# A change to a kernel

A Trainium2 kernel in raw Bass. Each change is traced through the code before it is run; then its result is given, and at the end why.

## The inputs

From the reference program:

~~~python
D_MODEL = 1024
BATCH = 1
SEQ = 1024
DEPTH = 1
ATT_HEADS = 8
ATT_KV_HEADS = 2
ATT_GROUP = ATT_HEADS // ATT_KV_HEADS
ATT_HEAD_DIM = 64
WINDOW = 128
ATT_BLOCK = 128
ROPE_THETA = 500000.0
ROPE_DIM = ATT_HEAD_DIM // 4
DN_HEADS = 4
DN_KEY_DIM = 128
DN_VAL_DIM = 128
DN_CONV = 4
DN_CHUNK = 64
ATT_Q_W = ATT_HEADS * ATT_HEAD_DIM
ATT_KV_W = ATT_KV_HEADS * ATT_HEAD_DIM
DN_QK_W = DN_HEADS * DN_KEY_DIM
DN_V_W = DN_HEADS * DN_VAL_DIM
DN_QKV_W = 2 * DN_QK_W + DN_V_W
MIX_W = ATT_Q_W + DN_V_W
IN_W = ATT_Q_W + 2 * ATT_KV_W + DN_QKV_W + DN_V_W + 2 * DN_HEADS
IN_SPLITS = (ATT_Q_W,
             ATT_Q_W + ATT_KV_W,
             ATT_Q_W + 2 * ATT_KV_W,
             ATT_Q_W + 2 * ATT_KV_W + DN_QKV_W,
             ATT_Q_W + 2 * ATT_KV_W + DN_QKV_W + DN_V_W,
             ATT_Q_W + 2 * ATT_KV_W + DN_QKV_W + DN_V_W + DN_HEADS)
PEER_HEADS = 8
PEER_KEYS = 128
PEER_EXPERTS = PEER_KEYS * PEER_KEYS
PEER_QDIM = 256
PEER_HALF = PEER_QDIM // 2
def setup_inputs(seed: int = 0):
    key = jax.random.key(seed)
    ks = jax.random.split(key, 17)
    f32 = jnp.float32
    def nrm(k, shape, scale):
        return jax.random.normal(k, shape, f32) * scale
    def gain(k, shape):
        return 1.0 + 0.02 * jax.random.normal(k, shape, f32)
    return {
        'x': nrm(ks[0], (BATCH, SEQ, D_MODEL), 1.0),
        'norm1_w': gain(ks[1], (DEPTH, D_MODEL)),
        'w_in': nrm(ks[2], (DEPTH, D_MODEL, IN_W), D_MODEL ** -0.5),
        'att_q_norm': gain(ks[3], (DEPTH, ATT_HEAD_DIM)),
        'att_k_norm': gain(ks[4], (DEPTH, ATT_HEAD_DIM)),
        'att_sinks': nrm(ks[5], (DEPTH, ATT_HEADS), 0.5),
        'dn_conv_w': nrm(ks[6], (DEPTH, DN_CONV, DN_QKV_W), DN_CONV ** -0.5),
        'dn_A_log': jnp.log(jax.random.uniform(ks[7], (DEPTH, DN_HEADS), f32, 1.0, 16.0)),
        'dn_dt_bias': 1.0 + 0.1 * jax.random.normal(ks[8], (DEPTH, DN_HEADS), f32),
        'dn_out_norm': gain(ks[9], (DEPTH, DN_VAL_DIM)),
        'w_out': nrm(ks[10], (DEPTH, MIX_W, D_MODEL), MIX_W ** -0.5),
        'norm2_w': gain(ks[11], (DEPTH, D_MODEL)),
        'peer_w_query': nrm(ks[12], (DEPTH, D_MODEL, PEER_HEADS * PEER_QDIM), D_MODEL ** -0.5),
        'peer_sub_keys1': nrm(ks[13], (DEPTH, PEER_KEYS, PEER_HALF), PEER_HALF ** -0.5),
        'peer_sub_keys2': nrm(ks[14], (DEPTH, PEER_KEYS, PEER_HALF), PEER_HALF ** -0.5),
        'peer_expert_down': nrm(ks[15], (DEPTH, PEER_EXPERTS, D_MODEL), D_MODEL ** -0.5),
        'peer_expert_up': nrm(ks[16], (DEPTH, PEER_EXPERTS, D_MODEL), PEER_HEADS ** -0.5),
    }
def setup_inputs(seed=0):
    import zlib
    import numpy as np
    out = dict(_drawn_inputs(seed))
    spreads = {}
    factors = {'att_q_norm': 6.416,
     'att_k_norm': 6.986,
     'att_sinks': 200.0,
     'dn_dt_bias': 37.891,
     'dn_out_norm': 9.298,
     'dn_A_log': 4.795,
     'norm2_w': 9.699}
    for name, (base, spread) in spreads.items():
        noise = np.random.default_rng([zlib.crc32(name.encode()), seed]).standard_normal(out[name].shape)
        drawn = base * np.exp(spread * noise) if base else spread * noise
        out[name] = jnp.asarray(drawn.astype(out[name].dtype))
    for name, factor in factors.items():
        out[name] = (out[name] * factor).astype(out[name].dtype)
    return out
~~~

## The kernel

This version passes the check below. Parts that the changes do not touch are left out, as marked.

~~~python
from contextlib import ExitStack
import numpy as np
import concourse.bass as bass
from concourse import mybir
F32 = mybir.dt.float32
U32 = mybir.dt.uint32
ALU = mybir.AluOpType
ACT = mybir.ActivationFunctionType
AX = mybir.AxisListType
P = 128
SEQ, D = 1024, 1024
TILES, KT = SEQ // P, D // P
AH, KVH, HD, ROPE = 8, 2, 64, 16
DH, DK, CONV = 4, 128, 4
QK_W = (AH + KVH) * HD
DN0 = QK_W + KVH * HD
GATE0 = DN0 + 3 * DH * DK
BETA0 = GATE0 + DH * DK
# ... lines 19 to 25 stand in the diff
LEVELS = 7
RING = 8
# ... lines 28 to 30 left out
NW = 2
DIAGS = 16
# ... lines 33 to 35 left out
C_ID, C_ONE, C_TRI, C_LEV = 0, P, 2 * P, 3 * P
C_M0 = C_LEV + LEVELS * P
C_M1 = C_M0 + 2 * P
C_IOTA = C_M1 + 2 * P
C_EPS = C_IOTA + TOPK
# ... lines 41 to 57 stand in the diff
        def sem(name):
            return ctx.enter_context(nc.semaphore(name))
        def steps(name, n):
            return Steps(sem(name), n)
        down_ring = sb("down_ring", [P, RING, D])
        up_ring = sb("up_ring", [P, RING, D])
        wring = sb("wring", [P, NW, KT * CH])
# ... lines 65 to 67 left out
        xt = sb("xt", [P, D + ROPE])
        hT = sb("hT", [P, KT, P])
        proj = sb("proj", [P, IN_W])
# ... lines 71 to 73 left out
        bufA = sb("bufA", [P, 2048])
        bufB = sb("bufB", [P, 2048])
        st = sb("st", [P, 96])
        gs = sb("gs", [P, 24, DH])
        cin = sb("cin", [P, 12, CONV - 1 + P])
        ya = sb("ya", [P, 12, P])
        yb = sb("yb", [P, 12, P])
        state = sb("state", [P, DH, P])
        mix = sb("mix", [P, D])
# ... lines 83 to 101 left out
        W = ctx.enter_context(nc.psum_tensor("W", [P, 6, 512], F32))
# ... lines 103 to 106 left out
        eps = cst[:, C_EPS:C_EPS + 1]
        norm1 = col[:, K_N1:K_N1 + KT]
# ... lines 109 to 128 left out
        dec = proj[:, 0:512].rearrange("p (h i) -> p h i", h=DH)
        lm = proj[:, DN0:DN0 + 1024].rearrange("p (n h i) -> p n h i", n=2, h=DH)
        intra = proj[:, DN0 + 1024:DN0 + 1536].rearrange("p (h i) -> p h i", h=DH)
        sabf = mix[:, 0:256].rearrange("p (s m) -> p s m", s=2)
# ... lines 133 to 138 stand in the diff
            return ap.rearrange("p a b -> p (a b)")
        def over_last(ap, n):
            return ap.unsqueeze(2).broadcast_to([P, ap.shape[1], n])
# ... lines 142 to 144 left out
        x_in = sem("x_in")
        w_in = [sem(f"w_in{i}") for i in range(NW)]
        down_in = [sem(f"down_in{i}") for i in range(RING)]
# ... lines 148 to 157 stand in the diff
        GT = steps("gate_step", 21)
        SG = steps("silu_gate", 1)
        CO = steps("core_step", 18)
        LV = steps("level_step", 4 * LEVELS)
        LM = steps("level_mask", LEVELS)
        OU = steps("out_step", 9)
# ... lines 164 to 167 left out
        idx_ready = sem("idx_ready")
        handed = sem("handed")
        handed_late = sem("handed_late")
        down_free = sem("down_free")
        gelu_done = sem("gelu_done")
        wgt_done = sem("wgt_done")
        diag_done = sem("diag_done")
        up_free = sem("up_free")
        out_ready = sem("out_ready")
# ... lines 177 to 245 stand in the diff
            for reg in (tile_no, late_no, down_no, up_no):
                pool.reg_mov(reg, DIAGS - RING if reg is up_no else 0)
            def wait_next(sem_, reg):
                pool.reg_add(reg, reg, 1)
                pool.wait_ge(consts_in, 48)
                pool.wait_ge(sem_, reg)
# ... lines 252 to 261 left out
            def tile(last):
                for k in range(SLOTS):
                    if k + DOT_LEAD < SLOTS or not last:
                        down((k + DOT_LEAD) % SLOTS)
                    if k == HALF:
                        wait_next(handed_late, late_no)
                    wait_next(up_free, up_no)
# ... lines 269 to 273 left out
            tile(True)
        @block.tensor
# ... lines 276 to 308 stand in the diff
                last.then_inc(DN.sem, 1)
                pe.wait_ge(AT.sem, AT.upto(t, 8))
                transposes(bank(0), [flat(qk2[:, 2 * j:2 * j + 2, :]) for j in range(4)])
                pe.transpose(W[:, 1, 0:P], flat(qk2[:, AH:AH + KVH, :]), ident).then_inc(AT.sem, 1)
            def scores_seg(t):
                pe.wait_ge(AT.sem, AT.upto(t, 11))
# ... lines 315 to 321 left out
            def pv_seg(t):
# ... lines 323 to 335 left out
            def qk_norm_seg(t):
# ... lines 337 to 343 left out
            def decay_seg(t):
# ... lines 345 to 349 left out
                pe.matmul(W[:, 1, :], ones, flat(db), start=True, stop=True).then_inc(GT.sem, 1)
            def core_a(t):
                for hh in range(DH):
                    pe.matmul(bank(2)[:, hh, :], ya[:, 4 + hh, :], ya[:, 4 + hh, :], start=True, stop=True)
                for hh in range(DH):
                    last = pe.matmul(bank(3)[:, hh, :], ya[:, 4 + hh, :], ya[:, hh, :], start=True, stop=True)
                last.then_inc(CO.sem, 1)
# ... lines 357 to 363 stand in the diff
                for hh in range(DH):
                    last = pe.matmul(bank(0)[:, hh, :], ya[:, hh, :], state[:, hh, :], start=True, stop=True)
                last.then_inc(CO.sem, 1)
            def level(m):
                def seg(t):
                    pe.wait_ge(LM.sem, LM.upto(t, m + 1))
                    if m:
                        pe.wait_ge(LV.sem, LV.upto(t, 4 * m))
                    else:
                        pe.wait_ge(CO.sem, CO.upto(t, 4))
                    for hh in range(DH):
                        last = pe.matmul(bank(2)[:, hh, :], lm[:, m % 2, hh, :], inv[:, hh, :], start=True, stop=True)
                    last.then_inc(LV.sem, 1)
                    pe.wait_ge(LV.sem, LV.upto(t, 4 * m + 2))
                    for hh in range(DH):
                        last = pe.matmul(bank(4)[:, hh, :], yy[:, hh, :], invT[:, hh, :], start=True, stop=True)
                    if m < LEVELS - 1:
                        for hh in range(DH):
                            last = pe.matmul(bank(3)[:, hh, :], invT[:, hh, :], yy[:, hh, :], start=True, stop=True)
                    last.then_inc(LV.sem, 1)
# ... lines 384 to 395 left out
            def mix_seg(t):
                pe.wait_ge(CO.sem, CO.upto(t, 18))
                transposes(bank(0), [mix[:, P * j:P * j + P] for j in range(4)])
                transposes(bank(1), [mix[:, P * j:P * j + P] for j in range(4, 8)]).then_inc(OU.sem, 1)
# ... lines 400 to 406 stand in the diff
                transposes(bank(0), [h2[:, P * j:P * j + P] for j in range(4)])
                transposes(bank(1), [h2[:, P * j:P * j + P] for j in range(4, 8)]).then_inc(OU.sem, 1)
            def query(c):
# ... lines 410 to 421 stand in the diff
                                         for j in range(4)]).then_inc(QT.sem, 1)
                pe.wait_ge(QT.sem, QT.upto(t, 2 * c + 2))
                for j in range(4):
                    last = pe.matmul(W[:, 2 + c, P * j:P * j + P], bufB[:, CH * c + P * j:CH * c + P * j + P],
                                     keysT[:, j % 2, :], start=True, stop=True)
# ... lines 427 to 444 stand in the diff
                                         start=k == 0, stop=k == SLOTS - 1)
                    last.then_inc(up_free, 1)
            interleaved(pe, segments, slots)
        @block.scalar
        def _(act):
# ... lines 450 to 477 stand in the diff
                for g in range(3):
                    last = act.copy(cin[:, 4 * g:4 * g + 4, CONV - 1:], bank(2 + g))
                last.then_inc(DN.sem, 1)
                act.wait_ge(AT.sem, AT.upto(t, 9))
                act.copy(qT[:, :, :], bank(0)).then_inc(AT.sem, 1)
            def scores_seg(t):
                act.wait_ge(AT.sem, AT.upto(t, 16))
                for hh in range(AH):
                    act.activation(bufA[:, 256 * hh:256 * hh + 256], bufA[:, 256 * hh:256 * hh + 256], ACT.Exp,
                                   bias=st[:, 40 + hh:41 + hh], accum_out=st[:, 56 + hh:57 + hh])
                act.activation(st[:, 64:72], st[:, 48:56], ACT.Exp).then_inc(AT.sem, 1)
            def pv_seg(t):
# ... lines 490 to 493 left out
            def qk_norm_seg(t):
# ... lines 495 to 499 left out
                act.activation(yb[:, 0:8, :], W[:, 2:4, :].rearrange("p b (n i) -> p (b n) i", n=4), ACT.Sqrt,
                               bias=eps).then_inc(DN.sem, 1)
# ... lines 502 to 505 left out
            def decay_seg(t):
# ... lines 507 to 514 left out
            def none(t):
                pass
            def level(m):
                def seg(t):
                    act.wait_ge(LV.sem, LV.upto(t, 4 * m + 1))
                    act.copy(yy[:, :, :], bank(2)).then_inc(LV.sem, 1)
# ... lines 521 to 533 left out
            def norm2_seg(t):
                act.wait_ge(OU.sem, OU.upto(t, 3))
                act.activation(h, x2[:, :], ACT.Square, accum_out=st[:, 80:81]).then_inc(OU.sem, 1)
                act.wait_ge(OU.sem, OU.upto(t, 4))
                act.activation(st[:, 81:82], st[:, 80:81], ACT.Sqrt, bias=eps, scale=1.0 / D).then_inc(OU.sem, 1)
                act.wait_ge(OU.sem, OU.upto(t, 8))
                for g in range(2):
                    last = act.copy(hT[:, 4 * g:4 * g + 4, :], bank(g))
                last.then_inc(OU.sem, 1)
# ... lines 543 to 549 stand in the diff
                return seg
# ... lines 551 to 571 stand in the diff
        @block.vector
# ... lines 573 to 583 stand in the diff
            dve.memset(v2[:, :, :], 0.0).then_inc(cleared, 1)
            dve.memset(cin[:, :, :], 0.0).then_inc(cleared, 1)
# ... lines 586 to 588 left out
            dve.tensor_scalar(gs[:, 22, :], gs[:, 23, :], -1.0, None, ALU.mult).then_inc(negA.sem, 1)
            dve.wait_ge(negA.sem, 2)
            dve.wait_ge(cleared, 4)
            def norm1_seg(t):
                dve.wait_ge(N1.sem, N1.upto(t, 2))
                dve.reciprocal(st[:, 2:3], st[:, 1:2]).then_inc(N1.sem, 1)
                dve.wait_ge(N1.sem, N1.upto(t, 5))
                for g in range(2):
# ... lines 597 to 602 stand in the diff
                dve.wait_ge(AT.sem, AT.upto(t, 1))
                dve.tensor_reduce(st[:, 10:20], h[:, 0:QK_W].rearrange("p (n d) -> p n d", d=HD), AX.X,
                                  ALU.add).then_inc(AT.sem, 1)
                dve.wait_ge(AT.sem, AT.upto(t, 3))
                dve.reciprocal(st[:, 30:40], st[:, 20:30]).then_inc(AT.sem, 1)
                dve.wait_ge(AT.sem, AT.upto(t, 4))
                qk3 = qk.rearrange("p (n d) -> p n d", d=HD)
                dve.tensor_tensor(qk3, proj[:, 0:QK_W].rearrange("p (n d) -> p n d", d=HD),
                                  over_last(st[:, 30:40], HD), ALU.mult).then_inc(AT.sem, 1)
# ... lines 612 to 619 left out
                dve.wait_ge(AT.sem, AT.upto(t, 6))
# ... lines 621 to 625 left out
                last.then_inc(AT.sem, 1)
                dve.wait_ge(AT.sem, AT.upto(t, 7))
                dve.tensor_tensor(x12[:, :, 0, :], rope_c[:, :, 0, :], rope_s[:, :, 1, :], ALU.subtract)
# ... lines 629 to 635 stand in the diff
                dve.wait_ge(MV.sem, MV.upto(t, 1))
                dve.tensor_copy(v2[:, 1, :], proj[:, QK_W:QK_W + P])
# ... lines 638 to 644 stand in the diff
                    last = dve.scalar_tensor_tensor(
                        out=s3[:, 2 * b:2 * b + 2, :], in0=bank(2 + b, 2), scalar=HD ** -0.5,
                        in1=over_mid(cst[:, c0:c0 + 2 * P], 2), op0=ALU.mult, op1=ALU.add)
                last.then_inc(AT.sem, 1)
                dve.wait_ge(AT.sem, AT.upto(t, 13))
                dve.tensor_reduce(st[:, 72:80], s3, AX.X, ALU.max).then_inc(AT.sem, 1)
                dve.wait_ge(AT.sem, AT.upto(t, 14))
                dve.tensor_tensor(st[:, 72:80], st[:, 72:80], sinks, ALU.max).then_inc(AT.sem, 1)
                dve.wait_ge(AT.sem, AT.upto(t, 15))
# ... lines 654 to 659 left out
            def conv_seg(t):
# ... lines 661 to 669 left out
                for i in range(2, CONV + 1):
                    dve.wait_ge(DN.sem, DN.upto(t, 2 * i))
                    dve.tensor_tensor(ya[:, :, :], ya[:, :, :], yb[:, :, :], ALU.add).then_inc(DN.sem, 1)
# ... lines 673 to 678 stand in the diff
                                  over_last(st[:, 72:80], HD), ALU.mult).then_inc(PT.sem, 1)
            def qk_norm_seg(t):
                dve.wait_ge(DN.sem, DN.upto(t, 13))
                dve.reciprocal(yb[:, 0:8, :], yb[:, 0:8, :]).then_inc(DN.sem, 1)
# ... lines 683 to 685 left out
                dve.tensor_tensor(ya[:, 4:8, :], ya[:, 4:8, :], yb[:, 4:8, :], ALU.mult).then_inc(DN.sem, 1)
            def decay_seg(t):
# ... lines 688 to 733 left out
            def core_a(t):
# ... lines 735 to 751 left out
            def level(m):
                def seg(t):
                    if m < LEVELS - 1:
                        masked(t, m + 1).then_inc(LM.sem, 1)
                    dve.wait_ge(LV.sem, LV.upto(t, 4 * m + 3))
                    if m < LEVELS - 1:
                        dve.tensor_tensor(inv, inv, bank(3), ALU.subtract)
                    dve.tensor_tensor(invT, invT, bank(4), ALU.subtract).then_inc(LV.sem, 1)
                return seg
            def core_b(t):
# ... lines 762 to 766 left out
                dve.tensor_tensor(state[:, :, :], state[:, :, :], bank(4), ALU.add).then_inc(CO.sem, 1)
                dve.wait_ge(CO.sem, CO.upto(t, 12))
                dve.tensor_reduce(gs[:, 20, :], o_sq, AX.X, ALU.add).then_inc(CO.sem, 1)
                dve.wait_ge(CO.sem, CO.upto(t, 14))
                dve.reciprocal(gs[:, 20, :], gs[:, 21, :]).then_inc(CO.sem, 1)
                dve.wait_ge(CO.sem, CO.upto(t, 15))
                dve.tensor_tensor(o_dn, o_dn, over_last(gs[:, 20, :], P), ALU.mult).then_inc(CO.sem, 1)
                dve.wait_ge(CO.sem, CO.upto(t, 16))
                dve.tensor_tensor(o_dn, o_dn, over_mid(dn_w, DH), ALU.mult).then_inc(CO.sem, 1)
# ... lines 776 to 782 stand in the diff
                dve.reciprocal(st[:, 82:83], st[:, 81:82]).then_inc(OU.sem, 1)
                dve.wait_ge(OU.sem, OU.upto(t, 6))
                dve.scalar_tensor_tensor(out=h2[:, :], in0=x2[:, :], scalar=st[:, 82:83], in1=norm2,
                                         op0=ALU.mult, op1=ALU.mult).then_inc(OU.sem, 1)
            s_in = flat(W[:, 2:6, :]).rearrange("p (n k) -> p n k", k=NKEY)
            def top(c):
# ... lines 789 to 791 left out
                own = proj[:, 1024:2048].rearrange("p (s m k) -> p s m k", s=2, k=TOPK)
# ... lines 793 to 797 left out
                def seg(t):
                    def after(k):
                        wait_before_max(TK, t, 15 * c + k)
# ... lines 801 to 864 left out
                    dve.scalar_tensor_tensor(out=idx[:, mine], in0=pick[:, 0, mine], scalar=float(NKEY),
                                             in1=pick[:, 1, mine], op0=ALU.mult, op1=ALU.add).then_inc(TK.sem, 1)
                return seg
            def gate_seg(t):
# ... lines 869 to 871 left out
                dve.tensor_reduce(gsum[:, 0, :], gates[:, :, :], AX.X, ALU.add).then_inc(SM.sem, 1)
                dve.wait_ge(SM.sem, SM.upto(t, 3))
                dve.reciprocal(gsum[:, 1, :], gsum[:, 0, :]).then_inc(SM.sem, 1)
# ... lines 875 to 907 stand in the diff
            dve.sem_inc(down_free, RING)
            interleaved(dve, segments, slots, DOT_LEAD, hand, final)
def kernel(x, norm1_w, w_in, att_q_norm, att_k_norm, att_sinks, dn_conv_w, dn_A_log, dn_dt_bias, dn_out_norm,
# ... lines 911 to 920 left out
    consts = np.concatenate(
# ... lines 922 to 924 left out
    def chunks(w):
# ... lines 926 to 931 left out
    arrays = {
# ... lines 933 to 936 left out
        "rows": np.concatenate([np.tile(att_q_norm[0], AH), np.tile(att_k_norm[0], KVH), dn_dt_bias[0], dn_A_log[0],
# ... lines 938 to 943 left out
    nc = bacc.Bacc("TRN2", target_bir_lowering=False, num_devices=1)
    arrays = {n: np.ascontiguousarray(a) for n, a in arrays.items()}
# ... lines 946 to 951 stand in the diff
~~~

## The check

Each version is built for the chip and then run in the instruction-level simulator with its race detector on. The run must end, and the outputs must be finite and agree with the reference within bounds. A version can fail by a data race, a semaphore race, a deadlock, NaN or inf, wrong values, a read of memory that it has not written, or a refusal by the build. The simulator fills memory that was never written with NaN and refuses most reads of bytes that still belong to an earlier tile.

## Change 1, to the kernel above

~~~diff
--- before.py
+++ after.py
@@ -19,7 +19,6 @@
 IN_W = BETA0 + 2 * DH
 CH = 512
 N_IN, N_OUT, N_QRY = -(-IN_W // CH), D // CH, 4
-CHUNKS = N_IN + N_OUT + N_QRY
 PH, NKEY, TOPK = 8, 128, 16
 SLOTS = PH * TOPK
 EPS = 1e-6
@@ -41,17 +40,58 @@
 C_W = C_EPS + 1
 K_N1, K_CONV, K_KEYS = 0, KT, KT + CONV * 12
 K_W = K_KEYS + 2 * NKEY
-SEG_SLOTS = ([4, 2] + [4] * N_IN + [4, 6, 4, 4, 6, 4] + [2] * LEVELS + [4, 4, 2, 4, 4]
-             + [4] * N_QRY + [4, 8, 8, 2])
-assert sum(SEG_SLOTS) == SLOTS and all(n % 2 == 0 for n in SEG_SLOTS)
+OWN, BOTH, LOADED = "own", "both", "loaded"
+SEG_SLOTS = {
+    OWN: [4, 2] + [4] * N_IN + [4, 4, 4, 4, 4, 4] + [4, 2] * 3 + [4] + [4, 2, 2, 4, 4] + [4] * N_QRY + [4, 6, 6, 4],
+    BOTH: [4, 4, 2, 2] + [2, 2] * N_IN + [2, 4, 4, 4, 4, 4] + [2, 4] * 3 + [2] + [4, 2, 4, 4, 4]
+    + [4] * N_QRY + [4, 6, 4, 2],
+    LOADED: [2, 2, 4] + [4, 6, 6, 6, 6, 4] + [4] * LEVELS + [4, 4, 4, 6, 4] + [4] * N_QRY + [4, 8, 6, 4],
+}
+class Place:
+    def __init__(self, r, mul, add):
+        self.r, self.mul, self.add = r, mul, add
+    def times(self, n, k=0):
+        if self.r is None:
+            return self.add * n + k
+        return self.r * (self.mul * n) + (self.add * n + k)
+    def scaled(self, n, k):
+        return Place(self.r, self.mul * n, self.add * n + k)
+    def before(self):
+        return Place(self.r, self.mul, self.add - 1)
+    def after(self):
+        return Place(self.r, self.mul, self.add + 1)
+class Tile:
+    def __init__(self, r, kind):
+        if kind == OWN:
+            first = r == 0
+            self.number = Place(None, 0, 0 if first else TILES - 1)
+            self.round = Place(None, 0, r)
+            self.in_group, self.tail_group = (Place(None, 0, g) for g in ((0, 1) if first else (3 * r - 1, 3 * r)))
+            self.copied = Place(None, 0, 0 if first else 2 * N_IN * r - N_IN)
+        else:
+            self.number = r.scaled(2, -1 if kind == BOTH else 0)
+            self.round = r
+            self.in_group = r.scaled(3, -1)
+            self.tail_group = r.scaled(3, 0 if kind == BOTH else 1)
+            self.copied = r.scaled(2 * N_IN, -N_IN)
+        self.first = self.number.r is None and self.number.add == 0
+        self.kind = kind
 class Steps:
     def __init__(self, sem, n):
         self.sem, self.n = sem, n
     def upto(self, t, k):
-        return t * self.n + k
+        return t.number.times(self.n, k)
+class RoundSteps(Steps):
+    def __init__(self, sem, n, first=0):
+        self.sem, self.n, self.first = sem, n, first
+    def upto(self, t, k):
+        return t.round.times(self.n, k - self.first * self.n)
+GROUP = N_IN
+assert GROUP == N_OUT + N_QRY and GROUP % NW == 0 and TILES % 2 == 0
+ROUNDS = TILES // 2
 def chunk_cols(c):
     return min(CH, IN_W - c * CH) if c < N_IN else CH
-def build(nc, x_rope, weights, experts_down, experts_up, rows, cols, consts, out):
+def build(nc, x_rope, weights, experts_down, experts_up, rows, cols, consts, spill, out):
     with ExitStack() as ctx:
         def sb(name, shape, dt=F32):
             return ctx.enter_context(nc.sbuf_tensor(name, shape, dt))
@@ -133,6 +173,10 @@
         pick = mix[:, 256:512].rearrange("p (s m) -> p s m", s=2)
         i16f = mix[:, 512:768].rearrange("p (n k) -> p n k", k=TOPK)
         out_sb = mix
+        xb = bufB[:, 0:D]
+        hb = bufA[:, D:2 * D]
+        hbT = ya[:, 4:12, :]
+        staged = [bufB[:, CH * c:CH * c + CH] for c in range(4)] + [hb[:, CH * c:CH * c + CH] for c in range(2)]
         def bank(b, n=4):
             return W[:, b, :].rearrange("p (n i) -> p n i", n=n)
         def flat(ap):
@@ -148,10 +192,16 @@
         up_in = [sem(f"up_in{i}") for i in range(RING)]
         negA = steps("neg_exp_a", 2)
         cleared = sem("cleared")
-        N1 = steps("norm1_step", 6)
-        MM = steps("chunk_mm", CHUNKS)
+        xb_in = sem("xb_in")
+        spilled = sem("spilled")
+        proj_in = sem("proj_in")
+        N1 = RoundSteps(sem("norm1_step"), 6)
+        NB = RoundSteps(sem("norm1_next"), 6, 1)
+        chunk_used = sem("chunk_used")
+        FP = RoundSteps(sem("first_product"), N_IN, 1)
         MV = steps("window_moved", 1)
-        EV = steps("chunk_out", N_IN + N_QRY)
+        in_copied = sem("in_copied")
+        QC = steps("query_copied", N_QRY)
         AT = steps("att_step", 19)
         PT = steps("probs_t", 5)
         DN = steps("dn_step", 16)
@@ -177,69 +227,108 @@
         stored = sem("stored")
         block = ctx.enter_context(nc.Block())
         PER_RING = 16 * SLOTS // RING
-        PER_W = 16 * CHUNKS // NW
+        PER_GROUP = 16 * GROUP // NW
+        def is_first(t):
+            return t.r is None and t.add == 0
+        def wait_projected(eng, t):
+            if t.kind == LOADED:
+                eng.wait_ge(proj_in, t.round.times(16))
+            else:
+                eng.wait_ge(in_copied, t.copied.times(1, 2 * N_IN if t.kind == BOTH else N_IN))
         def interleaved(eng, segments, slots, lead=0, hand=lambda t: None, final=lambda u, t: None):
-            assert len(segments) == len(SEG_SLOTS)
-            for seg in segments:
-                seg(0)
-            hand(0)
-            slots(0, 0, lead)
-            final(None, 0)
-            with eng.Fori(1, TILES) as t:
-                k = lead
-                for seg, n in zip(segments, SEG_SLOTS):
+            def body(t):
+                u, k = t.number.before(), lead
+                assert len(segments[t.kind]) == len(SEG_SLOTS[t.kind]) and sum(SEG_SLOTS[t.kind]) == SLOTS
+                for seg, n in zip(segments[t.kind], SEG_SLOTS[t.kind]):
                     seg(t)
-                    slots(t - 1, min(k, SLOTS), min(k + n, SLOTS))
+                    slots(u, min(k, SLOTS), min(k + n, SLOTS))
                     k += n
-                hand(t)
-                slots(t, 0, lead)
-                final(t - 1, t)
-            slots(TILES - 1, lead, SLOTS)
-            final(TILES - 1, None)
+                hand(t.number)
+                slots(t.number, 0, lead)
+                final(u, t.number)
+            t0, last = Tile(0, OWN), Tile(ROUNDS, OWN)
+            for seg in segments[OWN]:
+                seg(t0)
+            hand(t0.number)
+            slots(t0.number, 0, lead)
+            final(None, t0.number)
+            with eng.Fori(0, ROUNDS - 1) as pair:
+                r = Place(pair, 1, 1)
+                body(Tile(r, BOTH))
+                body(Tile(r, LOADED))
+            body(last)
+            slots(last.number, lead, SLOTS)
+            final(last.number, None)
         @block.sync
         def _(sp):
             sp.dma_start(cst[:, :], consts).then_inc(consts_in, 16)
             sp.dma_start(row[:, :], rows.broadcast_to([P, R_W])).then_inc(consts_in, 16)
             sp.dma_start(col[:, :], cols).then_inc(consts_in, 16)
             counted = sp.alloc_register("counted")
-            def wait_apart(sem_, t, n, k):
-                if isinstance(t, int):
-                    sp.wait_ge(sem_, t * n + k)
+            def wait_apart(sem_, place, n, k):
+                if place.r is None:
+                    sp.wait_ge(sem_, place.times(n, k))
                     return
-                sp.reg_mul(counted, t, n)
-                sp.reg_add(counted, counted, k)
+                sp.reg_mul(counted, place.r, place.mul * n)
+                sp.reg_add(counted, counted, place.add * n + k)
                 sp.wait_ge(consts_in, 48)
                 sp.wait_ge(sem_, counted)
+            def tokens(place):
+                return slice(place.add * P, place.add * P + P) if place.r is None else bass.ds(place.times(P), P)
+            def load_group(group, first_chunk, chunks, wait=True):
+                for c in chunks:
+                    if wait:
+                        sp.wait_ge(chunk_used, group.times(GROUP, c - NW + 1))
+                    n = chunk_cols(first_chunk + c)
+                    sp.dma_start(wring[:, c % NW, 0:KT * n],
+                                 weights[first_chunk + c, :, 0:KT * n]).then_inc(w_in[c % NW], 16)
             def load_x(t):
-                tok = slice(t * P, t * P + P) if isinstance(t, int) else bass.ds(t * P, P)
-                sp.dma_start(xt[:, :], x_rope[tok, :]).then_inc(x_in, 16)
-            def load_chunks(t, chunks, first=False):
-                for c in chunks:
-                    if not first:
-                        sp.wait_ge(MM.sem, MM.upto(t, c - NW + 1))
-                    n = chunk_cols(c)
-                    sp.dma_start(wring[:, c % NW, 0:KT * n], weights[c, :, 0:KT * n]).then_inc(w_in[c % NW], 16)
-            def next_tile(t):
-                wait_apart(OU.sem, t, OU.n, 3)
-                load_x(t + 1)
-                load_chunks(t + 1, range(NW))
-            def store_before(t):
-                u = t - 1
-                tok = slice(u * P, u * P + P) if isinstance(u, int) else bass.ds(u * P, P)
-                wait_apart(out_ready, t, 1, 0)
-                sp.dma_start(out[tok, :], out_sb[:, :]).then_inc(stored, 16)
-                wait_apart(stored, t, 16, 0)
-            load_x(0)
-            load_chunks(0, range(NW), first=True)
-            load_chunks(0, range(NW, CHUNKS))
-            next_tile(0)
-            with sp.Fori(1, TILES - 1) as t:
-                load_chunks(t, range(NW, CHUNKS))
-                next_tile(t)
-                store_before(t)
-            load_chunks(TILES - 1, range(NW, CHUNKS))
-            store_before(TILES - 1)
-            store_before(TILES)
+                sp.dma_start(xt[:, :], x_rope[tokens(t.number), :]).then_inc(x_in, 16)
+            def ahead(t):
+                wait_apart(OU.sem, t.number.before(), OU.n, 3)
+                load_x(t)
+                if t.kind == LOADED:
+                    load_group(t.tail_group, N_IN, range(NW))
+                    sp.wait_ge(spilled, t.round.times(32))
+                    sp.wait_ge(idx_ready, t.number.times(1))
+                    sp.dma_start(proj[:, :], spill).then_inc(proj_in, 16)
+                else:
+                    load_group(t.in_group, 0, range(NW))
+            def rest(t):
+                if t.kind == BOTH:
+                    wait_apart(idx_ready, t.number, 1, 0)
+                    sp.dma_start(xb, x_rope[tokens(t.number.after()), 0:D]).then_inc(xb_in, 16)
+                if t.kind != LOADED:
+                    load_group(t.in_group, 0, range(NW, N_IN))
+                if t.kind == BOTH:
+                    sp.wait_ge(in_copied, t.copied.times(1, 8))
+                    sp.dma_start(spill[:, 0:4 * CH], bufB[:, :]).then_inc(spilled, 16)
+                    load_group(t.tail_group, N_IN, range(NW))
+                    sp.wait_ge(in_copied, t.copied.times(1, 2 * N_IN))
+                    sp.dma_start(spill[:, 4 * CH:], hb[:, 0:IN_W - 4 * CH]).then_inc(spilled, 16)
+                load_group(t.tail_group, N_IN, range(0 if t.kind == OWN else NW, GROUP))
+            def store_before(place):
+                u = place.before()
+                wait_apart(out_ready, place, 1, 0)
+                sp.dma_start(out[tokens(u), :], out_sb[:, :]).then_inc(stored, 16)
+                wait_apart(stored, place, 16, 0)
+            t0, last = Tile(0, OWN), Tile(ROUNDS, OWN)
+            load_x(t0)
+            load_group(t0.in_group, 0, range(NW), wait=False)
+            rest(t0)
+            ahead(Tile(Place(None, 0, 1), BOTH))
+            with sp.Fori(0, ROUNDS - 1) as pair:
+                r = Place(pair, 1, 1)
+                t, t_next = Tile(r, BOTH), Tile(r, LOADED)
+                rest(t)
+                ahead(t_next)
+                store_before(t.number)
+                rest(t_next)
+                ahead(Tile(r.after(), BOTH))
+                store_before(t_next.number)
+            rest(last)
+            store_before(last.number)
+            store_before(last.number.after())
         @block.gpsimd
         def _(pool):
             tile_no, late_no, down_no, up_no = (pool.alloc_register(n) for n in ("tile_no", "late_no", "down_no", "up_no"))
@@ -276,33 +365,47 @@
         def _(pe):
             pe.wait_ge(consts_in, 48)
             pe.sem_inc(up_free, DIAGS)
-            def chunk(t, c, dst, src):
-                pe.wait_ge(w_in[c % NW], t * PER_W + 16 * (c // NW + 1))
-                n = chunk_cols(c)
+            def chunk(group, first_chunk, c, dst, src, done=chunk_used):
+                pe.wait_ge(w_in[c % NW], group.times(PER_GROUP, 16 * (c // NW + 1)))
+                n = chunk_cols(first_chunk + c)
                 wc = wring[:, c % NW, 0:KT * n].rearrange("p (k n) -> p k n", k=KT)
                 for k in range(KT):
                     last = pe.matmul(dst[:, 0:n], src[:, k, :], wc[:, k, :], start=k == 0, stop=k == KT - 1)
-                last.then_inc(MM.sem, 1)
+                last.then_inc(done, 1)
             def transposes(dst, blocks):
                 for j, b in enumerate(blocks):
                     last = pe.transpose(dst[:, j, :], b, ident)
                 return last
             def norm1_seg(t):
-                if not isinstance(t, int):
-                    pe.wait_ge(idx_ready, t)
+                if not t.first:
+                    pe.wait_ge(idx_ready, t.number.times(1))
                 pe.wait_ge(N1.sem, N1.upto(t, 4))
                 transposes(bank(0), [h[:, P * j:P * j + P] for j in range(4)])
                 transposes(bank(1), [h[:, P * j:P * j + P] for j in range(4, 8)]).then_inc(N1.sem, 1)
+            def norm1_next(t):
+                pe.wait_ge(NB.sem, NB.upto(t, 4))
+                transposes(bank(0), [hb[:, P * j:P * j + P] for j in range(4)])
+                transposes(bank(1), [hb[:, P * j:P * j + P] for j in range(4, 8)]).then_inc(NB.sem, 1)
             def project(c):
                 def seg(t):
+                    n = 2 * c if t.kind == BOTH else c
                     if c == 0:
                         pe.wait_ge(N1.sem, N1.upto(t, 6))
-                    if c >= 4:
-                        pe.wait_ge(EV.sem, EV.upto(t, c - 3))
-                    chunk(t, c, W[:, 2 + c % 4, :], hT)
+                    if n >= 4:
+                        pe.wait_ge(in_copied, t.copied.times(1, n - 3))
+                    chunk(t.in_group, 0, c, W[:, 2 + n % 4, :], hT, FP.sem if t.kind == BOTH else chunk_used)
+                return seg
+            def project_next(c):
+                def seg(t):
+                    n = 2 * c + 1
+                    if c == 0:
+                        pe.wait_ge(NB.sem, NB.upto(t, 6))
+                    if n >= 4:
+                        pe.wait_ge(in_copied, t.copied.times(1, n - 3))
+                    chunk(t.in_group, 0, c, W[:, 2 + n % 4, :], hbT)
                 return seg
             def transpose_seg(t):
-                pe.wait_ge(EV.sem, EV.upto(t, N_IN))
+                wait_projected(pe, t)
                 for g in range(3):
                     last = transposes(bank(2 + g), [proj[:, DN0 + P * b:DN0 + P * b + P]
                                                     for b in range(4 * g, 4 * g + 4)])
@@ -357,7 +460,7 @@
                 pe.wait_ge(DN.sem, DN.upto(t, 16))
                 pe.wait_ge(SG.sem, SG.upto(t, 1))
                 pe.wait_ge(GT.sem, GT.upto(t, 20))
-                if isinstance(t, int):
+                if t.first:
                     pe.wait_ge(cleared, 4)
                 for hh in range(DH):
                     pe.matmul(bank(5)[:, hh, :], ya[:, 4 + hh, :], state[:, hh, :], start=True, stop=True)
@@ -400,7 +503,7 @@
             def project_out(c):
                 def seg(t):
                     pe.wait_ge(OU.sem, OU.upto(t, 2))
-                    chunk(t, N_IN + c, W[:, 2 + c, :], hT)
+                    chunk(t.tail_group, N_IN, c, W[:, 2 + c, :], hT)
                 return seg
             def norm2_seg(t):
                 pe.wait_ge(OU.sem, OU.upto(t, 7))
@@ -410,12 +513,12 @@
                 def seg(t):
                     if c < N_QRY:
                         pe.wait_ge(OU.sem, OU.upto(t, 9))
-                        chunk(t, N_IN + N_OUT + c, W[:, 2 + c, :], hT)
+                        chunk(t.tail_group, N_IN, N_OUT + c, W[:, 2 + c, :], hT)
                     if c > 0:
                         keys(t, c - 1)
                 return seg
             def keys(t, c):
-                pe.wait_ge(EV.sem, EV.upto(t, N_IN + c + 1))
+                pe.wait_ge(QC.sem, QC.upto(t, c + 1))
                 if c >= 2:
                     pe.wait_ge(QT.sem, QT.upto(t, 2 * c - 2))
                 transposes(bank(c % 2), [bufA[:, CH * c + P * j:CH * c + P * j + P]
@@ -427,18 +530,23 @@
                 last.then_inc(SC.sem, 1)
             def none(t):
                 pass
-            segments = [none, norm1_seg] + [project(c) for c in range(N_IN)] + [
-                transpose_seg, scores_seg, pv_seg, qk_norm_seg, decay_seg, core_a] + [
+            tail = [transpose_seg, scores_seg, pv_seg, qk_norm_seg, decay_seg, core_a] + [
                 level(m) for m in range(LEVELS)] + [core_b, mix_seg, project_out(0), project_out(1), norm2_seg] + [
                 query(c) for c in range(N_QRY + 1)] + [none, none, none]
+            segments = {
+                OWN: [none, norm1_seg] + [project(c) for c in range(N_IN)] + tail,
+                BOTH: [none, norm1_seg, project(0), norm1_next, project_next(0), none]
+                + [f(c) for c in range(1, N_IN) for f in (project, project_next)] + tail,
+                LOADED: [none, none, none] + tail,
+            }
             def slots(u, k0, k1):
                 if k0 == k1:
                     return
                 if k0 == 0:
-                    pe.wait_ge(handed_late, u + 1)
+                    pe.wait_ge(handed_late, u.times(1, 1))
                 for k in range(k0, k1):
-                    pe.wait_ge(diag_done, u * SLOTS + k + 1)
-                    pe.wait_ge(up_in[k % RING], u * PER_RING + 16 * (k // RING + 1))
+                    pe.wait_ge(diag_done, u.times(SLOTS, k + 1))
+                    pe.wait_ge(up_in[k % RING], u.times(PER_RING, 16 * (k // RING + 1)))
                     for c in range(2):
                         last = pe.matmul(acc[:, c, :], diag[:, k % DIAGS, :],
                                          up_ring[:, k % RING, CH * c:CH * c + CH],
@@ -450,28 +558,51 @@
             act.wait_ge(consts_in, 48)
             act.activation(gs[:, 23, :], row[:, R_AL:R_AL + DH], ACT.Exp).then_inc(negA.sem, 1)
             def norm1_seg(t):
-                if not isinstance(t, int):
-                    act.wait_ge(idx_ready, t)
-                act.wait_ge(x_in, t * 16 + 16)
+                if not t.first:
+                    act.wait_ge(idx_ready, t.number.times(1))
+                act.wait_ge(x_in, t.number.times(16, 16))
                 act.activation(h, xt[:, 0:D], ACT.Square, accum_out=st[:, 0:1]).then_inc(N1.sem, 1)
                 act.wait_ge(N1.sem, N1.upto(t, 1))
                 act.activation(st[:, 1:2], st[:, 0:1], ACT.Sqrt, bias=eps, scale=1.0 / D).then_inc(N1.sem, 1)
                 act.wait_ge(N1.sem, N1.upto(t, 3))
                 act.activation(h, xt[:, 0:D], ACT.Copy, scale=st[:, 2:3]).then_inc(N1.sem, 1)
-            def copy_chunk(t, c, dst, src):
-                act.wait_ge(MM.sem, MM.upto(t, c + 1))
-                act.copy(dst, src).then_inc(EV.sem, 1)
+            def norm1_next(t):
+                act.wait_ge(xb_in, t.round.times(16))
+                act.activation(hb, xb, ACT.Square, accum_out=st[:, 3:4]).then_inc(NB.sem, 1)
+                act.wait_ge(NB.sem, NB.upto(t, 1))
+                act.activation(st[:, 4:5], st[:, 3:4], ACT.Sqrt, bias=eps, scale=1.0 / D).then_inc(NB.sem, 1)
+                act.wait_ge(NB.sem, NB.upto(t, 3))
+                act.activation(hb, xb, ACT.Copy, scale=st[:, 5:6]).then_inc(NB.sem, 1)
+            def qk_square(t):
+                if t.kind == LOADED:
+                    act.wait_ge(x_in, t.number.times(16, 16))
+                    wait_projected(act, t)
+                else:
+                    act.wait_ge(in_copied, t.copied.times(1, 3 if t.kind == BOTH else 2))
+                act.activation(h[:, 0:QK_W], proj[:, 0:QK_W], ACT.Square).then_inc(AT.sem, 1)
+            def qk_rms(t):
+                act.wait_ge(AT.sem, AT.upto(t, 2))
+                act.activation(st[:, 20:30], st[:, 10:20], ACT.Sqrt, bias=eps,
+                               scale=1.0 / HD).then_inc(AT.sem, 1)
             def project(c):
                 def seg(t):
                     if c == 2:
-                        act.wait_ge(EV.sem, EV.upto(t, 2))
-                        act.activation(h[:, 0:QK_W], proj[:, 0:QK_W], ACT.Square).then_inc(AT.sem, 1)
+                        qk_square(t)
                     if c == 3:
-                        act.wait_ge(AT.sem, AT.upto(t, 2))
-                        act.activation(st[:, 20:30], st[:, 10:20], ACT.Sqrt, bias=eps,
-                                       scale=1.0 / HD).then_inc(AT.sem, 1)
+                        qk_rms(t)
                     n = chunk_cols(c)
-                    copy_chunk(t, c, proj[:, CH * c:CH * c + n], W[:, 2 + c % 4, 0:n])
+                    if t.kind == BOTH:
+                        act.wait_ge(FP.sem, FP.upto(t, c + 1))
+                    else:
+                        act.wait_ge(chunk_used, t.in_group.times(GROUP, c + 1))
+                    bank_no = 2 + (2 * c if t.kind == BOTH else c) % 4
+                    act.copy(proj[:, CH * c:CH * c + n], W[:, bank_no, 0:n]).then_inc(in_copied, 1)
+                return seg
+            def project_next(c):
+                def seg(t):
+                    n = chunk_cols(c)
+                    act.wait_ge(chunk_used, t.in_group.times(GROUP, c + 1))
+                    act.copy(staged[c][:, 0:n], W[:, 2 + (2 * c + 1) % 4, 0:n]).then_inc(in_copied, 1)
                 return seg
             def transpose_seg(t):
                 act.wait_ge(DN.sem, DN.upto(t, 2))
@@ -543,7 +674,8 @@
             def query(c):
                 def seg(t):
                     if c < N_QRY:
-                        copy_chunk(t, N_IN + N_OUT + c, bufA[:, CH * c:CH * c + CH], W[:, 2 + c, :])
+                        act.wait_ge(chunk_used, t.tail_group.times(GROUP, N_OUT + c + 1))
+                        act.copy(bufA[:, CH * c:CH * c + CH], W[:, 2 + c, :]).then_inc(QC.sem, 1)
                     if c > 0:
                         act.wait_ge(QT.sem, QT.upto(t, 2 * c - 1))
                         act.copy(bufB[:, CH * c - CH:CH * c], W[:, (c - 1) % 2, :]).then_inc(QT.sem, 1)
@@ -551,21 +683,26 @@
             def gate_exp(t):
                 act.wait_ge(SM.sem, SM.upto(t, 1))
                 act.activation(gates[:, :, :], gates[:, :, :], ACT.Exp).then_inc(SM.sem, 1)
-            segments = [none, norm1_seg] + [project(c) for c in range(N_IN)] + [
-                transpose_seg, scores_seg, pv_seg, qk_norm_seg, decay_seg, none] + [
+            tail = [transpose_seg, scores_seg, pv_seg, qk_norm_seg, decay_seg, none] + [
                 level(m) for m in range(LEVELS)] + [core_b, mix_seg, none, none, norm2_seg] + [
                 query(c) for c in range(N_QRY + 1)] + [none, gate_exp, none]
+            segments = {
+                OWN: [none, norm1_seg] + [project(c) for c in range(N_IN)] + tail,
+                BOTH: [none, norm1_seg, project(0), norm1_next, project_next(0), none]
+                + [f(c) for c in range(1, N_IN) for f in (project, project_next)] + tail,
+                LOADED: [none, qk_square, qk_rms] + tail,
+            }
             def slots(u, k0, k1):
                 for k in range(k0, k1, 2):
-                    act.wait_ge(down_free, u * SLOTS + RING + k + 2)
+                    act.wait_ge(down_free, u.times(SLOTS, RING + k + 2))
                     act.activation(act_s[:, k:k + 2], dots[:, k:k + 2], ACT.Gelu).then_inc(gelu_done, 1)
-                    act.wait_ge(gelu_done, u * (SLOTS // 2) + k // 2 + 1)
+                    act.wait_ge(gelu_done, u.times(SLOTS // 2, k // 2 + 1))
                     for j in (k, k + 1):
                         act.activation(wgt[:, j:j + 1], act_s[:, j:j + 1], ACT.Copy,
                                        scale=gatesc[:, j:j + 1]).then_inc(wgt_done, 1)
-                    act.wait_ge(wgt_done, u * SLOTS + k + 2)
+                    act.wait_ge(wgt_done, u.times(SLOTS, k + 2))
                     for j in (k, k + 1):
-                        act.wait_ge(up_free, u * SLOTS + j + 1)
+                        act.wait_ge(up_free, u.times(SLOTS, j + 1))
                         act.activation(diag[:, j % DIAGS, :], ident, ACT.Copy,
                                        scale=wgt[:, j:j + 1]).then_inc(diag_done, 1)
             interleaved(act, segments, slots, DIAG_LEAD)
@@ -573,11 +710,11 @@
         def _(dve):
             level_reg = dve.alloc_register("level_reg")
             def wait_before_max(stage, t, k):
-                if isinstance(t, int):
+                if t.number.r is None:
                     dve.wait_ge(stage.sem, stage.upto(t, k))
                     return
-                dve.reg_mul(level_reg, t, stage.n)
-                dve.reg_add(level_reg, level_reg, k)
+                dve.reg_mul(level_reg, t.number.r, t.number.mul * stage.n)
+                dve.reg_add(level_reg, level_reg, t.number.add * stage.n + k)
                 dve.wait_ge(consts_in, 48)
                 dve.wait_ge(stage.sem, level_reg)
             dve.memset(kTw[:, :], 0.0).then_inc(cleared, 1)
@@ -597,6 +734,14 @@
                     last = dve.tensor_tensor(hT[:, 4 * g:4 * g + 4, :], bank(g),
                                              over_last(norm1[:, 4 * g:4 * g + 4], P), ALU.mult)
                 last.then_inc(N1.sem, 1)
+            def norm1_next(t):
+                dve.wait_ge(NB.sem, NB.upto(t, 2))
+                dve.reciprocal(st[:, 5:6], st[:, 4:5]).then_inc(NB.sem, 1)
+                dve.wait_ge(NB.sem, NB.upto(t, 5))
+                for g in range(2):
+                    last = dve.tensor_tensor(hbT[:, 4 * g:4 * g + 4, :], bank(g),
+                                             over_last(norm1[:, 4 * g:4 * g + 4], P), ALU.mult)
+                last.then_inc(NB.sem, 1)
             def none(t):
                 pass
             def qk_seg(t):
@@ -629,7 +774,7 @@
                 dve.tensor_tensor(x12[:, :, 1, :], rope_c[:, :, 1, :], rope_s[:, :, 0, :],
                                   ALU.add).then_inc(AT.sem, 1)
             def transpose_seg(t):
-                dve.wait_ge(EV.sem, EV.upto(t, N_IN))
+                wait_projected(dve, t)
                 dve.tensor_copy(v2[:, 0, :], v2[:, 1, :])
                 dve.tensor_copy(kTw[:, 0:P], kTw[:, P:2 * P]).then_inc(MV.sem, 1)
                 dve.tensor_copy(cin[:, :, 0:CONV - 1], cin[:, :, P:P + CONV - 1]).then_inc(DN.sem, 1)
@@ -638,7 +783,9 @@
                 dve.wait_ge(AT.sem, AT.upto(t, 9))
                 dve.tensor_copy(kTw[:, P:2 * P], W[:, 1, 0:P]).then_inc(AT.sem, 1)
             def softmax_seg(t):
-                c0 = C_M0 if isinstance(t, int) else C_M1
+                c0 = C_M0 if t.first else C_M1
+                if t.kind == BOTH:
+                    dve.wait_ge(spilled, t.round.times(32))
                 s3 = bufA[:, :].rearrange("p (n k) -> p n k", n=AH)
                 dve.wait_ge(AT.sem, AT.upto(t, 12))
                 for b in range(4):
@@ -673,6 +820,8 @@
                     if i < CONV:
                         dve.wait_ge(DN.sem, DN.upto(t, 2 * i + 1))
                         tap(yb, i).then_inc(DN.sem, 1)
+                if t.kind == LOADED:
+                    dve.wait_ge(stored, t.number.before().times(16))
                 dve.wait_ge(AT.sem, AT.upto(t, 19))
                 dve.wait_ge(PT.sem, PT.upto(t, 4))
                 dve.tensor_tensor(mix[:, 0:512].rearrange("p (n d) -> p n d", d=HD), bank(0, AH),
@@ -776,7 +925,7 @@
                 dve.wait_ge(CO.sem, CO.upto(t, 17))
                 dve.tensor_tensor(mix[:, 512:D], flat(o_dn), proj[:, GATE0:BETA0], ALU.mult).then_inc(CO.sem, 1)
             def out_seg(t):
-                dve.wait_ge(MM.sem, MM.upto(t, N_IN + N_OUT))
+                dve.wait_ge(chunk_used, t.tail_group.times(GROUP, N_OUT))
                 dve.tensor_tensor(x2[:, :], xt[:, 0:D], flat(W[:, 2:4, :]), ALU.add).then_inc(OU.sem, 1)
             def norm2_seg(t):
                 dve.wait_ge(OU.sem, OU.upto(t, 5))
@@ -875,33 +1024,37 @@
                 dve.wait_ge(SM.sem, SM.upto(t, 4))
                 dve.tensor_tensor(gates[:, :, :], gates[:, :, :], over_last(gsum[:, 1, :], TOPK),
                                   ALU.mult).then_inc(idx_ready, 1)
-            segments = [none, norm1_seg, none, none, none, qk_seg, none, none,
-                        transpose_seg, softmax_seg, conv_seg, qk_norm_seg, decay_seg, core_a] + [
+            tail = [transpose_seg, softmax_seg, conv_seg, qk_norm_seg, decay_seg, core_a] + [
                 level(m) for m in range(LEVELS)] + [core_b, none, none, out_seg, norm2_seg] + [
                 none, none] + [top(c) for c in range(N_QRY)] + [gate_seg, none]
+            segments = {
+                OWN: [none, norm1_seg, none, none, none, qk_seg, none, none] + tail,
+                BOTH: [none, norm1_seg, none, norm1_next, none, none] + [none] * 4 + [qk_seg] + [none] * 5 + tail,
+                LOADED: [none, none, qk_seg] + tail,
+            }
             def slots(u, k0, k1):
                 for k in range(k0, k1):
-                    dve.wait_ge(down_in[k % RING], u * PER_RING + 16 * (k // RING + 1))
+                    dve.wait_ge(down_in[k % RING], u.times(PER_RING, 16 * (k // RING + 1)))
                     down = down_ring[:, k % RING, :]
                     dve.tensor_tensor_reduce(out=down, in0=down, in1=h2c[:, :], scale=1.0, scalar=0.0,
                                              op0=ALU.mult, op1=ALU.add, accum_out=dots[:, k:k + 1]).then_inc(down_free, 1)
             def hand(t):
-                if not isinstance(t, int):
-                    dve.wait_ge(down_free, t * SLOTS + RING)
-                    dve.wait_ge(wgt_done, t * SLOTS)
-                dve.wait_ge(idx_ready, t + 1)
+                if not is_first(t):
+                    dve.wait_ge(down_free, t.times(SLOTS, RING))
+                    dve.wait_ge(wgt_done, t.times(SLOTS))
+                dve.wait_ge(idx_ready, t.times(1, 1))
                 dve.tensor_copy(idxc[:, :], idx[:, :])
                 dve.tensor_copy(idxu[:, 0:HALF], idx[:, 0:HALF])
                 dve.tensor_copy(gatesc[:, :], flat(gates[:, :, :]))
                 dve.tensor_copy(h2c[:, :], h2[:, :]).then_inc(handed, 1)
-                dve.wait_ge(handed, t + 1)
+                dve.wait_ge(handed, t.times(1, 1))
             def final(u, t):
                 if u is not None:
-                    dve.wait_ge(up_free, u * SLOTS + DIAGS + SLOTS)
+                    dve.wait_ge(up_free, u.times(SLOTS, DIAGS + SLOTS))
                     if t is None:
-                        dve.wait_ge(stored, 16 * u)
+                        dve.wait_ge(stored, u.times(16))
                     dve.tensor_tensor(out_sb[:, :], x2c[:, :], flat(acc[:, :, :]), ALU.add).then_inc(out_ready, 1)
-                    dve.wait_ge(out_ready, u + 1)
+                    dve.wait_ge(out_ready, u.times(1, 1))
                 if t is not None:
                     dve.tensor_copy(idxu[:, HALF:SLOTS], idx[:, HALF:SLOTS])
                     dve.tensor_copy(x2c[:, :], x2[:, :]).then_inc(handed_late, 1)
@@ -946,6 +1099,7 @@
     aps = [nc.dram_tensor(n, a.shape, mybir.dt.from_np(a.dtype), kind="ExternalInput").ap()
            for n, a in arrays.items()]
     out = nc.dram_tensor("out", (SEQ, D), F32, kind="ExternalOutput").ap()
-    build(nc, *aps, out)
+    spill = nc.dram_tensor("spill", (P, IN_W), F32, kind="Internal").ap()
+    build(nc, *aps, spill, out)
     r = run_bass_kernel_spmd(nc, [arrays], core_ids=[0])
     return r.results[0]["out"].reshape(1, SEQ, D)
~~~

### Trace

1. Diff, in order.
- `SEG_SLOTS` becomes three tables. New `Place`, `Tile` and `RoundSteps` replace integer tile numbers in waits.
- New views: `xb` (bufB 0:1024), `hb` (bufA 1024:2048), `hbT` (ya blocks 4..11), `staged` (bufB in four, hb in two).
- Semaphores: MM and EV go; `chunk_used`, `in_copied`, `QC`, `FP`, `NB`, `xb_in`, `spilled`, `proj_in` come.
- `interleaved` runs tile 0, three rounds of BOTH and LOADED, then a last OWN tile.
- SP loads weights per group, spills the second projection to DRAM and reloads it into `proj`.
- PE, ACT and DVE gain `norm1_next`, PE and ACT `project_next`; waits are renamed. DVE gains waits on `spilled` and `stored`.
- Host: `spill` (P, IN_W), Internal.

2. Constants. DN0=768, GATE0=2304, BETA0=2816, IN_W=2824, so N_IN=6 and GROUP=6=2+4. OWN sums 6+24+24+22+16+16+20=128 over 34 entries. BOTH sums 12+24+22+20+18+16+16=128 over 42. LOADED sums 8+32+28+22+16+22=128 over 29. The common tail is 26 segments on PE, ACT and DVE, with heads of 8, 16 and 3. All three engines match, so the asserts hold.

3. Numbering. `r = Place(pair, 1, 1)`, pair 0..2, so r=1,2,3. BOTH is tile 2r-1 (1,3,5), LOADED 2r (2,4,6), last 7. Groups: tile 0 uses 0,1; round 1 uses 2,3,4; round 2 uses 5,6,7; round 3 uses 8,9,10; last uses 3*4-1=11 and 12. The final `ahead(Tile(r.after(), BOTH))` at r=3 loads tile 7 and group 11, agreeing with `last`. In the first loop body, u = number.before() = 0.

4. Counts. `in_copied`: tile 0 gives 6, each BOTH gives 12, LOADED none. `copied` is 6, 18, 30, and 42 for the last. N1 rises by 6 in tile 0, each BOTH and the last; `upto` uses the round: 0, 6, 12, 18, 24. NB and FP subtract one round, so r=1 starts at 0. `chunk_used` rises 6 per group because the first product increments FP instead. `w_in` rises 48 per group per slot: three chunks of 16. All agree.

5. Weight ring. Can a chunk be overwritten between its two products? Loading chunk c waits `group.times(GROUP, c - NW + 1)`; for group 2, c=2, that is 13, met only by `project_next(0)`. Tail c=0 in group 3 waits 17: in-chunk 4 used. The slot stays whole.

6. PSUM banks in BOTH. Product n writes bank 2+n%4; n=4 waits `in_copied` at copied+1, hence the bank's preceding copy; n=11 waits copied+8, product 7. ACT reads the same number. Banks 2..5 from the previous tile: `norm1_seg` waits `idx_ready`, after DVE's selection. Banks 0 and 1: `norm1_next` transposes follow `project(0)`, which waited N1 at 6, so DVE's reads into hT are complete. Ordered.

7. Does `xb` land on live bytes? SP waits `wait_apart(idx_ready, t.number, 1, 0)`; for tile 1 that is 1, after tile 0's key matmuls have read bufB and selection is over. `staged[0]` later overwrites xb: xb's last read leads to NB 4, PE transposes, NB 5, hbT, NB 6, product 1, then the copy. The chain closes it. The same chain frees hb before `staged[4]`, and hbT is read until product 11, ahead of `transpose_seg`'s wait for all 12 copies and therefore of the conv data that refills ya.

8. Spill contents. The first DMA waits copied+8; products 1,3,5,7 are staged 0..3, all 2048 columns of bufB. The second waits copied+12 and stores 776 columns: 512 plus chunk 5's 264. 2048+776=2824, so `spill` is fully written before `dma_start(proj[:, :], spill)`, which waits `spilled` at 32r. Both spills may be in flight on one semaphore; can a partial sum pass? The waits ask for 32r, the full total of both, and the Trainium skill's DMA page says an intermediate value identifies no bytes but the complete increment does. No race.

9. Who next writes bufB and upper bufA? Softmax writes all of bufA and waits `spilled` 32r in BOTH; its AT steps precede Exp and the later probability work. `qk_square` writes `h[:, 0:QK_W]`. The definitions of `h`, `qk` and the rope scratch are among the left-out lines, so whether `qk` meets the staged ranges cannot be settled from print. Nothing printed places it there.

10. `proj` reload. SP waits `idx_ready` at 2r, so tile 2r-1 has finished with proj, including DVE's `own` view. PE, ACT (in `qk_square`) and DVE wait `proj_in` 16r before their projected reads; `qk_seg` waits AT 1 behind ACT's. Reusing `spill` next round follows ACT's earlier `proj_in` wait. xt for LOADED loads after OU 3 of the previous tile, and ACT waits `x_in`.

11. `out_sb` is mix. In LOADED, `conv_seg` waits `t.number.before().times(16)` = 16(2r-1), every store through tile 2r-2. In BOTH and the last tile, SP passed `wait_apart(stored, ...)` before `rest`, and the chunks from c=2 on depend on that. Ordered without a direct wait.

12. Deadlock? Does SP block on LOADED's `idx_ready` before the store? Gate precedes `hand` and `final`, and `final` of tile 2r-2 needs only slots already in body 2r-1. SP then stores, and LOADED's conv wait is met. The tail's first two weights are already in. In BOTH, ACT segment 10 waits AT 2 from DVE segment 10, which waits AT 1 from ACT segment 8. NB exchanges sit at segment 3 on each engine. Slot steps still reach at most 8, as before. No cycle.

13. Numeric paths. Reciprocal, scale and norm1 gain repeat for `hb`; st columns 3..5 are written before use. The mask is C_M0 only for `t.first`; the last OWN tile takes C_M1. Tile order is sequential, so state, cin and the key window carry correctly. `tokens` for xb is the tile after, 2r, whose output is added from the separately loaded xt. Final stores cover tiles 6 and 7.

14. Operands: ACT and DVE touch PSUM, DMA only SBUF and DRAM, products stay within 512 columns. SBUF does not grow. Register demand of the longer expressions is not decidable from print.

15. Forecast. No fault follows from the printed lines. The riskiest new access is the staging of the second projection in bufB and hb while the first tile advances; softmax's `spilled` wait at 32r closes it, leaving the hidden `qk` placement as the remaining doubt. A pass is expected.

Verdict before the run: it passes the check (chance of passing: 77 in 100).

### Result

The version passed the check.

## Why change 1 passed

A near version failed with a data race:

~~~text
RaceCondition: Single-core race (core 0)
WRITE(mix) without proper synchronization with prior op READ(mix) that updates stored to 16, but this WRITE only waited on stored >= 0. The prior op is SDMA packets on HWDGE queue of SP (qSPDynamicHW) engines 0,1,2,3,4,5,6,7,8,9,10,11,12,13,14,15 (#36 on engine 0).
Prior Instruction I-186 :  SP DMACopy out=[dt.float32@out_set:R[SP_tmp_184][[1024, 128], [1, 1024]], R64[SP_bcreg1_lo:SP_bcreg1_hi]] in=[dt.float32@mix_set:[[1024, 128], [1, 1024]], R64[SP_bcreg1_lo:SP_bcreg1_hi]] queue=qSPDynamicHW mode=Copy oob_is_err=True cce_op=AluOpType.bypass single_packet=False ant_dge_precooked=True  update:S[stored]+=16
[cut]
~~~

From that version to this one:

~~~diff
--- before.py
+++ after.py
@@ -821,4 +821,6 @@
                         dve.wait_ge(DN.sem, DN.upto(t, 2 * i + 1))
                         tap(yb, i).then_inc(DN.sem, 1)
+                if t.kind == LOADED:
+                    dve.wait_ge(stored, t.number.before().times(16))
                 dve.wait_ge(AT.sem, AT.upto(t, 19))
                 dve.wait_ge(PT.sem, PT.upto(t, 4))
~~~

The near version broke at `mix`, which is also `out_sb`. In `final` DVE writes tile 2r-2's output there at the end of BOTH tile 2r-1, and SP stores it in `store_before(t.number)`, only after `ahead(t_next)`.

The removed SP loop ran `load_chunks(t, range(NW, CHUNKS))` after the previous `store_before`, whose last line waits on `stored`. Every tile needed those later input chunks before its projection was complete, so its `mix` write came after the store. BOTH tiles from round 2 on, and the last tile, still have that chain.

LOADED tiles lose it. Their input is `sp.dma_start(proj[:, :], spill)`, issued in `ahead(t_next)` before the store, so `wait_projected` says nothing about that store. The line that restores the order is `dve.wait_ge(stored, t.number.before().times(16))`: for tile 2r it asks for 16(2r-1), all stores of tiles 0 to 2r-2.

The near version differs only by that line and its `if`. Its message has a DVE-side or other WRITE of `mix` against SP's DMA read I-186, which raises `stored` to 16: the store of tile 0, with the writer having waited only for `stored >= 0`. The writing instruction is cut off; it is likely `conv_seg`'s write of `mix[:, 0:512]` in tile 2. The rule, that a write must be ordered after a DMA's read, here by its completion semaphore, is shown by the message.

The trace in hindsight. The forecast was right. Step 11 decided it: it set LOADED's direct wait at 16(2r-1) against the weight-chunk chain of the other tiles. It did not spell out that the `proj` reload is issued before the store.

Step 11 is false for round 1: "In BOTH and the last tile, SP passed `wait_apart(stored, ...)` before `rest`". Before tile 1's `rest`, SP has run no `store_before`; the order is safe there because no store of `mix` exists yet.

Step 15 ranked the `spilled` wait as guarding the riskiest access; the near version shows a failure at `stored`.

Step 9 rested on the left-out definitions of `h`, `qk` and the rope scratch, and step 14 left register demand open. The result settles both for the build and simulator only; a chip run is not run.

To carry over. When some loop trips stop using a load that was issued after a store's completion wait, check whether that load was what ordered the next write of the stored buffer, and whether those trips wait on the store's semaphore themselves.
